# A change to a kernel

A Trainium2 kernel in Tile for eight cores. Each change is traced through the code before it is run; then its result is given, and at the end why.

## The inputs

From the reference program:

~~~python
D_MODEL = 1024
BATCH = 1
SEQ = 128
DEPTH = 1
DEC_BATCH = 1
DEC_SEQ = 1024
PAST_LEN = 128
GRID_W = 64
N_HEADS_A = 8
HEAD_K = 128
HEAD_V = 128
D_A = N_HEADS_A * HEAD_V
N_GROUPS_B = 4
GROUP_B = 128
D_B = N_GROUPS_B * GROUP_B
CHUNK = 32
EPS = 1e-6
SPLITS = (D_A, 2 * D_A, 3 * D_A, 4 * D_A, 5 * D_A, 5 * D_A + D_B, 5 * D_A + 2 * D_B,
          5 * D_A + 2 * D_B + D_MODEL)
D_IN = 5 * D_A + 2 * D_B + 2 * D_MODEL
kernel_name = "hgrn2_fnet_gated_diffusion_step"
_drawn_inputs = setup_float32
def setup_float32(seed: int = 0) -> dict:
    key = jax.random.key(0)
    ks = jax.random.split(key, 16)
    D = D_MODEL
    f32 = jnp.float32
    return {
        "x_prompt": jax.random.normal(ks[0], (BATCH, SEQ, D), f32),
        "x_sample": jax.random.normal(ks[1], (DEC_BATCH, DEC_SEQ, D), f32),
        "state_hgrn": 0.3 * jax.random.normal(ks[2], (DEC_BATCH, DEPTH, 2, N_HEADS_A, HEAD_K, HEAD_V), f32),
        "c": jax.random.normal(ks[3], (DEC_BATCH, D), f32),
        "c_ctx": jax.random.normal(ks[4], (D,), f32),
        "norm_w": 1.0 + 0.01 * jax.random.normal(ks[5], (DEPTH, D), f32),
        "w_ada": 0.5 * D ** -0.5 * jax.random.normal(ks[6], (DEPTH, D, 3 * D), f32),
        "b_ada": 0.02 * jax.random.normal(ks[7], (DEPTH, 3 * D), f32),
        "w_in": D ** -0.5 * jax.random.normal(ks[8], (DEPTH, D, D_IN), f32),
        "lb_raw": 0.5 * jax.random.normal(ks[9], (DEPTH, 2, D_A), f32),
        "gnorm_w": 1.0 + 0.01 * jax.random.normal(ks[10], (DEPTH, D_A), f32),
        "w_pa": D_A ** -0.5 * jax.random.normal(ks[11], (DEPTH, D_A, D), f32),
        "w_pb": D_B ** -0.5 * jax.random.normal(ks[12], (DEPTH, D_B, D), f32),
        "w_o": D ** -0.5 * jax.random.normal(ks[13], (DEPTH, D, D), f32),
        "final_norm_w": 1.0 + 0.01 * jax.random.normal(ks[14], (D,), f32),
    }
def setup_float32(seed=0):
    import zlib
    import numpy as np
    out = dict(_drawn_inputs(seed))
    spreads = {}
    factors = {'state_hgrn': 200.0, 'norm_w': 16.872, 'gnorm_w': 200.0, 'final_norm_w': 179.858}
    for name, (base, spread) in spreads.items():
        noise = np.random.default_rng([zlib.crc32(name.encode()), seed]).standard_normal(out[name].shape)
        drawn = base * np.exp(spread * noise) if base else spread * noise
        out[name] = __import__('jax').numpy.asarray(drawn.astype(out[name].dtype))
    for name, factor in factors.items():
        out[name] = (out[name] * factor).astype(out[name].dtype)
    return out
def setup_inputs():
    return {k: jnp.asarray(v).astype(jnp.bfloat16) for k, v in setup_float32(0).items()}
~~~

## The kernel

This version passes the check below. Parts that the changes do not touch are left out, as marked.

~~~python
import numpy as np
import ml_dtypes
import concourse.bass as bass
from concourse import mybir
from concourse.libnrt import PhysicalAddress
from concourse.replica_groups import get_dma_mask_from_physical, logical_to_physical_core_id
BF = mybir.dt.bfloat16
F32 = mybir.dt.float32
U8 = mybir.dt.uint8
AF = mybir.ActivationFunctionType
ALU = mybir.AluOpType
ALL = ("core_a", "core_b", "hbm")
EPS = 1e-6
T = 1152
NCH = 9
GROUPS = [list(range(8))]
# ... lines 17 to 23 left out
def _tables():
# ... lines 25 to 29 left out
        return np.concatenate([np.sin(a), np.cos(a)], axis=-1).astype(bf)
    def dft(n, scale):
        j = np.arange(n)
        a = 2 * np.pi * ((j[:, None] * j[None, :]) % n) / n
        return (np.cos(a) * scale), (np.sin(a) * scale)
    cl, sl = dft(1024, 1 / 32.0)
    cp, sp = dft(128, 1 / np.sqrt(128.0))
    cc, sc = dft(128, 1 / np.sqrt(128.0))
    chan = np.concatenate(
# ... lines 39 to 50 stand in the diff
    fl[:, 0:513] = cl[:, 0:513]
    fl[:, 520:1032] = sl[:, 0:512]
    return {
        "posr": emb(16),
        "posc": np.tile(emb(64), (2, 1)),
# ... lines 56 to 63 left out
def _arms(tc):
    for arm in tc.SwitchCoreId([mybir.EngineType.Pool], n=128):
        me = arm.logical % 8
        phys = [logical_to_physical_core_id(arm.logical - me + r, arm.node_id_4, trn_type="TRN2") for r in range(8)]
        yield me, [PhysicalAddress.from_phys(p) for p in phys], [get_dma_mask_from_physical(arm.pa.phys, p) for p in phys]
def split_engines(me, legal):
    free = 0xFFFF
    masks = {}
# ... lines 72 to 74 left out
        masks[r] = sum(got)
        free &= ~masks[r]
    return masks
def exchange(tc, cc, sem, pieces):
    for me, pa, legal in _arms(tc):
        masks = split_engines(me, legal)
        cc.remote_dma_fused(
            [
                bass.RemoteDMATransfer(
                    dma_engine_mask=masks[r],
                    pieces=[
                        ([bass.Src(src)], [bass.Dst(dst, rid=pa[r].rid, pnc=pa[r].pnc, write_sem=sem.sem)])
                        for src, dst in pieces(me, r)
                    ],
                )
                for r in range(8)
            ]
        )
def kernel(tc, ins, outs):
    nc = tc.nc
    pid = nc.partition_id()
    tab = {k: nc.inline_tensor(v, name="tab_" + k) for k, v in _tables().items()}
# ... lines 97 to 101 left out
    with ExitStack() as es:
        sb = es.enter_context(tc.sbuf_pool(name="sb", bufs=1))
        wk = es.enter_context(tc.sbuf_pool(name="wk", bufs=2))
        px_cm = tc.sbuf_pool(name="px", bufs=1)
        px = px_cm.__enter__()
        ps = es.enter_context(tc.psum_pool(name="ps", bufs=4))
        def bank(shape, dt=F32, tag="s"):
            return ps.tile(shape, dt, tag=tag, name="bank")
        onesm = sb.tile([128, 128], BF, name="onesm")
# ... lines 111 to 117 left out
        xt = sb.tile([128, 1024], BF, name="xt")
        rown = px.tile([128, 512], BF, name="rown")
        nc.sync.dma_start(out=xt[:], in_=xs_d[0].rearrange("(h r i) f -> h r i f", h=2, r=8)[:, bass.ds(pid, 1)])
        nc.sync.dma_start(
            out=rown[:],
            in_=tab["posr"][:, :].rearrange("(h r) f -> h r f", h=2)[:, bass.ds(pid, 1), :].broadcast_to([2, 64, 512]),
# ... lines 124 to 140 stand in the diff
            t = wbig[:, i, :].rearrange("p (k c) -> p k c", c=128)
            c0 = 0
            d = None
            for col, n in segs:
                d = nc.sync.dma_start(
                    out=t[:, :, c0 : c0 + n], in_=w_in[0, :, bass.ds(col, n)].rearrange("(k p) c -> p k c", p=128)
# ... lines 147 to 167 stand in the diff
            pt = bank([128, 8, 128], BF)
            for k in range(8):
                nc.tensor.transpose(pt[:, k, :], xn[:, k * 128 : k * 128 + 128], ident[:])
# ... lines 171 to 238 stand in the diff
        w_za, _ = wseg(5, (pid * 128 + 4096, 128))
        w_ga, _ = wseg(6, (pid * 128 + 6144, 128))
        w_gb, _ = wseg(7, (pid * 128 + 7168, 128))
        s0 = sb.tile([128, 2, 128], BF, name="s0")
        nc.sync.dma_start(out=s0[:], in_=ins["state_hgrn"][0, 0, :, 0].rearrange("d c v -> c d v"))
        chan = sb.tile([128, 128], BF, name="chan")
        nc.sync.dma_start(out=chan[:], in_=tab["chan"][bass.ds(pid % 2, 1), :, :].rearrange("a p c -> p (a c)"))
        px_cm.__exit__(None, None, None)
        pf_cm = tc.sbuf_pool(name="pf", bufs=1, reuse_waits="tile")
        pf = pf_cm.__enter__()
        fl = pf.tile([128, 8, 1040], BF, name="fl")
        cp = sb.tile([128, 256], BF, name="cp")
        gn_b = sb.tile([128, 1], BF, name="gn_b")
# ... lines 252 to 258 stand in the diff
                for k in range(8):
                    r = ht[:, k, t0 : t0 + n]
                    o = p[:, 0:n]
                    if perm:
                        r = r.rearrange("p (c j s) -> p c s j", j=4, s=32)
                        o = o.rearrange("p (c s j) -> p c s j", j=4, s=32)
                    nc.tensor.matmul(o, w[:, k, :], r, start=k == 0, stop=k == 7)
                evac(p[:, 0:n], t0, n)
        qs = sb.tile([128, T], BF, name="qs")
        f_f = sb.tile([128, T], F32, name="f_f")
        f_b = sb.tile([128, T], F32, name="f_b")
        g_f = sb.tile([128, T], BF, name="g_f")
        g_b = sb.tile([128, T], BF, name="g_b")
        ks_f = sb.tile([128, T], BF, name="ks_f")
        ks_b = sb.tile([128, T], BF, name="ks_b")
        qp_f = sb.tile([128, T], BF, name="qp_f")
        qp_b = sb.tile([128, T], BF, name="qp_b")
        ksum = sb.tile([128, T], BF, name="ksum")
        za = sb.tile([128, T], BF, name="za")
        zb = sb.tile([64, T], BF, name="zb")
        ut = sb.tile([128, T], BF, name="ut")
        vt = sb.tile([128, 9, 128], BF, name="vt")
        vtp = sb.tile([128, 9, 128], BF, name="vtp")
        ya_a = sb.tile([128, 8, 80], BF, name="ya_a")
        ya_b = sb.tile([128, 8, 64], BF, name="ya_b")
        yb = sb.tile([64, 8, 144], BF, name="yb")
        gates = sb.tile([128, 8, 2, 144], BF, name="gates")
        def by_token_owner(t, t0):
            return {0: t[:, :, 0:64], 512: t[:, :, 80:144], 1024: t[:, :, 64:80]}[t0]
        def as3(ap, t0):
            return ap.rearrange("p (s t) -> p s t", s=8)
        def silu_evac(dst):
            def f(p, t0, n):
                sg = wk.tile([128, 512], BF, name="sg")
                nc.scalar.activation(sg[:, 0:n], p, AF.Sigmoid)
                nc.vector.tensor_mul(dst[:, t0 : t0 + n], sg[:, 0:n], p)
            return f
        def forget_evac(f_, g_, k_):
            def f(p, t0, n):
                nc.scalar.activation(f_[:, t0 : t0 + n], p, AF.Sigmoid)
                nc.scalar.activation(k_[:, t0 : t0 + n], p, AF.Sigmoid, scale=-1.0)
                nc.vector.tensor_copy(g_[:, t0 : t0 + n], f_[:, t0 : t0 + n])
            return f
        def gate_evac(comp):
            def f(p, t0, n):
                nc.scalar.activation(by_token_owner(gates[:, :, comp, :], t0), as3(p, t0), AF.Sigmoid)
            return f
        def uz_evac(p, t0, n):
            nc.scalar.copy(ut[64:128, t0 : t0 + n], p[64:128])
# ... lines 308 to 317 stand in the diff
                    return bass.RemoteDMATransfer(
                        dma_engine_mask=mask,
                        srcs=[bass.Src(a) for a in src_dst[:1]],
                        dsts=[bass.Dst(src_dst[1] if src_dst else None, rid=pa[r].rid, pnc=pa[r].pnc, write_sem=cc.sems[0].sem)],
                    )
# ... lines 323 to 325 left out
            cc.wait_inc(cc.sems[0], 30, acquire=[ut[0:64]])
        nc.vector.tensor_copy(fl[0:1, 0, 0:1], ut[0:1, 0:1])
        nc.sync.dma_start(out=fl[:], in_=tab["fl"][:, :].rearrange("(k p) c -> p k c", p=128))
        nc.sync.dma_start(out=cp[:], in_=tab["cp"][:, :])
        xpown = pf.tile([16, 1024], BF, name="xpown")
        nc.sync.dma_start(out=xpown[:], in_=xp_d[0, bass.ds(pid * 16, 16), :])
        fnw = pf.tile([128, 1024], BF, name="fnw")
# ... lines 333 to 473 stand in the diff
            p = bank([128, 8, 128], BF)
            for n in range(8):
                nc.tensor.transpose(p[:, n, :], kk[:, n * 128 : n * 128 + 128], ident[:])
            nc.tensor.transpose(pk8[:, d, :], kk[:, 1024:1152], ident[:])
            cp_ = (nc.scalar.copy, nc.vector.tensor_copy)[d]
# ... lines 479 to 481 left out
        stf = [s0[:, 0, :], s0[:, 1, :]]
        newst = sb.tile([128, 2, 128], BF, name="newst")
        for g in range(4):
            p = bank([128, 2, 2, 128])
            for i in range(2):
                st = 2 * g + i
                for d in range(2):
                    n = 8 if st == 7 else st if d == 0 else 7 - st
                    nc.tensor.matmul(p[:, i, d, :], kt[d][:, n, :], vtp[:, n, :], start=True, stop=True)
            for i in range(2):
                st = 2 * g + i
                if st == 7:
                    nc.scalar.copy(newst[:], p[:, i])
# ... lines 495 to 509 stand in the diff
            if nn == 128:
                b = bank([128, 2, 128], tag=tag)
                p, pq = b[:, 0, :], b[:, 1, :]
            else:
                p, pq = bank([128, 512], tag=tag), bank([128, 512], tag=tag)
# ... lines 515 to 525 left out
            r1 = wk.tile([128, 512], F32, name="r1")
            nc.scalar.activation(r1[:, 0:nn], pq[:, 0:nn], AF.Ln, bias=epsc[:])
            nc.scalar.activation(r1[:, 0:nn], r1[:, 0:nn], AF.Exp, scale=-0.5)
            o1 = wk.tile([128, 512], BF, name="o1")
            nc.vector.scalar_tensor_tensor(o1[:, 0:nn], p[:, 0:nn], gn[:], r1[:, 0:nn], op0=ALU.mult, op1=ALU.mult)
# ... lines 531 to 565 stand in the diff
            nc.tensor.transpose(p[:, k, :], xt[:, k * 128 : k * 128 + 128], ident[:])
        nc.scalar.copy(xot[:, :, 0:64], p[:, :, 0:64])
        nc.scalar.copy(xot[:, :, 80:144], p[:, :, 64:128])
        p = bank([128, 8, 16], BF)
        for k in range(8):
            nc.tensor.transpose(p[:, k, :], xpown[:, k * 128 : k * 128 + 128], ident[0:16, 0:16])
        nc.scalar.copy(xot[:, :, 64:80], p[:])
        rcg = sb.tile([128, 8, 2, 144], BF, name="rcg")
        stall = sb.tile([128, 8, 2, 128], BF, name="stall")
        rca_a = sb.tile([128, 8, 80], BF, name="rca_a")
        rca_b = sb.tile([128, 8, 64], BF, name="rca_b")
        rcb = sb.tile([128, 4, 144], BF, name="rcb")
        with tc.collective(
# ... lines 579 to 589 stand in the diff
            cc.wait_inc(cc.sems[2], 16, acquire=[rca_a[:]])
            cc.wait_inc(cc.sems[3], 16, acquire=[rca_b[:]])
            cc.wait_inc(cc.sems[4], 16, acquire=[rcb[:]])
        gtb = f_f[:].rearrange("p (q c) -> p q c", c=144)
        for v, c0, n in ((0, 0, 64), (1, 64, 16), (0, 80, 64)):
# ... lines 595 to 597 left out
            nc.sync.dma_start(out=wo[:, k, :], in_=ins["w_o"][0, k * 128 : k * 128 + 128, :])
        mg = ks_f[:].rearrange("p (q c) -> p q c", c=144)
        m1 = ks_b[:].rearrange("p (q c) -> p q c", c=144)
        m2 = g_f[:].rearrange("p (q c) -> p q c", c=144)
        z = g_b[:].rearrange("p (q c) -> p q c", c=144)
# ... lines 603 to 608 stand in the diff
                for d in range(4):
                    w0 = (d0 + d) * 128
                    for k in range(8):
# ... lines 612 to 628 stand in the diff
                p = bank([128, 4, n])
                for d in range(4):
                    w0 = (d0 + d) * 128
                    for k in range(8):
                        nc.tensor.matmul(p[:, d, :], wo[:, k, w0 : w0 + 128], mg[:, k, c0 : c0 + n], start=k == 0, stop=k == 7)
                sl = (slice(None), slice(d0, d0 + 4), slice(c0, c0 + n))
                nc.vector.tensor_mul(z[sl], p[:], gtb[sl])
                nc.vector.tensor_add(z[sl], z[sl], xot[sl])
            p = bank([128, 1024], BF, tag="p")
            for k in range(8):
                nc.tensor.transpose(p[0:n, k * 128 : k * 128 + 128], z[:, k, c0 : c0 + n], ident[:])
            junk = wk.tile([128, 1024], BF, name="junk")
            s2 = wk.tile([128, 1], F32, name="s2")
            nc.scalar.activation(junk[0:n, :], p[0:n, :], AF.Square, accum_out=s2[0:n, :])
            zf = wk.tile([128, 1024], BF, name="xn")
            nc.vector.tensor_mul(zf[0:n, :], p[0:n, :], fnw[0:n, :])
            s3 = wk.tile([128, 1], F32, name="s3")
# ... lines 646 to 656 stand in the diff
        def to_rank0(cc, near, far, src, dst):
            for me, pa, legal in _arms(tc):
                if me:
                    cc.remote_dma_fused(
                        [
                            bass.RemoteDMATransfer(
                                dma_engine_mask=legal[0],
                                srcs=[bass.Src(src)],
                                dsts=[bass.Dst(dst[:, me], rid=pa[0].rid, pnc=pa[0].pnc, write_sem=(near if me < 4 else far).sem)],
# ... lines 666 to 668 left out
                else:
                    cc.wait_entry_barrier(synchronizes=[dst])
                    cc.wait_inc(near, sum(bin(legal[r]).count("1") for r in range(1, 4)), acquire=[dst[:, 1:4]])
                    cc.wait_inc(far, sum(bin(legal[r]).count("1") for r in range(4, 8)), acquire=[dst[:, 4:8]])
        with tc.collective(replica_groups=GROUPS, shared_outs=[ysall_a, ysall_b], sems=4) as cc:
            to_rank0(cc, cc.sems[0], cc.sems[1], ys_a[:], ysall_a)
            out_proj(80, 64, ys_b)
            to_rank0(cc, cc.sems[2], cc.sems[3], ys_b[:], ysall_b)
# ... lines 677 to 690 left out
~~~

## The check

Each version is built for the chip and then run in the instruction-level simulator with its race detector on. The run must end, and the outputs must be finite and agree with the reference within bounds. A version can fail by a data race, a semaphore race, a deadlock, NaN or inf, wrong values, a read of memory that it has not written, or a refusal by the build. The simulator fills memory that was never written with NaN and refuses most reads of bytes that still belong to an earlier tile. Tile gives a tile its slot at its first write; tiles of one tag take their slots in the order in which the code first writes them, while other ready work may be reordered; a deadlock over slots is found when the kernel is built.

## Change 1, to the kernel above

~~~diff
--- before.py
+++ after.py
@@ -39,12 +39,12 @@
         [cc.reshape(128, 2, 64), -sc.reshape(128, 2, 64)], axis=2
     ).transpose(1, 0, 2)
     s = np.arange(32)
-    masks = np.zeros((6, 32, 32), np.uint8)
+    masks = np.zeros((11, 32, 32), np.uint8)
     masks[0] = np.eye(32)
     for i, m in enumerate((1, 2, 4, 8, 16)):
         same = (s[:, None] // (2 * m)) == (s[None, :] // (2 * m))
-        diff = (s[:, None] // m) != (s[None, :] // m)
-        masks[i + 1] = same & diff
+        masks[2 * i + 1] = same & (s[:, None] // m < s[None, :] // m)
+        masks[2 * i + 2] = same & (s[:, None] // m > s[None, :] // m)
     masks = np.tile(masks.transpose(1, 0, 2), (4, 1, 1))
     chan = np.stack([np.concatenate([chan[e][64 * (1 - e) : 64 * (2 - e)], chan[e][64 * e : 64 * e + 64]]) for e in range(2)])
     fl = np.zeros((1024, 1040))
@@ -124,17 +124,17 @@
         )
         posc = sb.tile([128, 512], BF, name="posc")
         nc.scalar.dma_start(out=posc[:], in_=tab["posc"][:, :])
-        cvec = sb.tile([16, 128], BF, name="cvec")
-        nc.scalar.dma_start(out=cvec[0:8, :], in_=ins["c"][0, :].rearrange("(k p) -> k p", p=128))
-        nc.scalar.dma_start(out=cvec[8:16, :], in_=ins["c_ctx"][:].rearrange("(k p) -> k p", p=128))
         ident = sb.tile([128, 128], BF, name="ident")
-        nc.sync.dma_start(out=ident[:], in_=tab["ident"][:, :])
+        nc.scalar.dma_start(out=ident[:], in_=tab["ident"][:, :])
+        cvec = sb.tile([24, 128], BF, name="cvec")
+        for i, row in enumerate((ins["c"][0, :], ins["c_ctx"][:], ins["norm_w"][0, :])):
+            nc.scalar.dma_start(out=cvec[8 * i : 8 * i + 8, :], in_=row.rearrange("(k p) -> k p", p=128))
+        bada = sb.tile([1, 384], BF, name="bada")
+        nc.sync.dma_start(out=bada[:], in_=ins["b_ada"][:, :])
         wada = px.tile([128, 8, 384], BF, name="wada")
         wada_d = ins["w_ada"][0].rearrange("(k p) m -> p k m", p=128)
         nc.sync.dma_start(out=wada[:, 0:4], in_=wada_d[:, 0:4])
         nc.sync.dma_start(out=wada[:, 4:8], in_=wada_d[:, 4:8])
-        bada = sb.tile([1, 384], BF, name="bada")
-        nc.sync.dma_start(out=bada[:], in_=ins["b_ada"][:, :])
         xp = px.tile([128, 1024], BF, name="xp")
         wbig = sb.tile([128, 8, 1024], BF, name="wbig")
         def wseg(i, *segs):
@@ -147,21 +147,32 @@
                 )
                 c0 += n
             return t, d
-        w_ff, _ = wseg(0, (pid * 128 + 1024, 128))
+        w_q, _ = wseg(0, (pid * 128, 128))
         identf = sb.tile([16, 16], F32, name="identf")
         nc.sync.dma_start(out=identf[:], in_=tab["identf"][:, :])
-        nw_b = sb.tile([128, 8], BF, name="nw_b")
-        nc.sync.dma_start(out=nw_b[:], in_=ins["norm_w"][0, :].rearrange("(k p) -> p k", p=128))
         nc.sync.dma_start(out=xp[:], in_=xp_d[0])
         pw = bank([128, 128], tag="p")
-        for _ in range(44):
-            nc.tensor.matmul(pw[:], onesm[:], onesm[:], start=True, stop=True)
-        def normed(x, name):
+        def spin(n):
+            for _ in range(n):
+                nc.tensor.matmul(pw[:], onesm[:], onesm[:], start=True, stop=True)
+        spin(36)
+        pc = bank([128, 24], BF)
+        tc.keep_in_program_order(nc.tensor.transpose(pc[:], cvec[:], ident[0:24, 0:24]))
+        csig = sb.tile([128, 16], F32, name="csig")
+        nc.scalar.activation(csig[:], pc[:, 0:16], AF.Sigmoid)
+        csil = sb.tile([128, 8, 2], BF, name="csil")
+        nw_b = sb.tile([128, 8], F32, name="nw_b")
+        spin(14)
+        def normed(x, name, first=()):
             junk = wk.tile([128, 1024], BF, name="junk")
-            ss = sb.tile([128, 1], F32, name="ss_" + name)
-            nc.scalar.activation(junk[:], x[:], AF.Square, accum_out=ss[:])
+            ss = sb.tile([128, 2], F32, name="ss_" + name)
+            for h in (1, 0):
+                nc.scalar.activation(
+                    junk[:, h * 512 : h * 512 + 512], x[:, h * 512 : h * 512 + 512], AF.Square, accum_out=ss[:, h : h + 1]
+                )
             rstd = sb.tile([128, 1], F32, name="rstd_" + name)
-            nc.vector.tensor_scalar(rstd[:], ss[:], 1.0 / 1024, EPS, op0=ALU.mult, op1=ALU.add)
+            nc.vector.tensor_add(rstd[:], ss[:, 0:1], ss[:, 1:2])
+            nc.vector.tensor_scalar(rstd[:], rstd[:], 1.0 / 1024, EPS, op0=ALU.mult, op1=ALU.add)
             nc.gpsimd.tensor_tensor(rstd[:], rstd[:], nhalf[:, 0:1], op=ALU.pow)
             xn = wk.tile([128, 1024], BF, name="xn")
             nc.vector.tensor_scalar(xn[:], x[:], rstd[:], None, op0=ALU.mult)
@@ -171,68 +182,72 @@
             return pt
         nc.vector.tensor_add(xt[:, 512:1024], xt[:, 512:1024], posc[:])
         nc.vector.tensor_add(xt[:, 0:512], xt[:, 0:512], rown[:])
-        pt = normed(xt, "s")
-        xg = px.tile([128, 8, 128], BF, name="xg")
-        nc.vector.tensor_copy(xg[:, 0:4], pt[:, 0:4])
-        nc.scalar.copy(xg[:, 4:8], pt[:, 4:8])
-        xall = px.tile([128, 8, 8, 128], BF, name="xall")
-        pc = bank([128, 16], BF)
-        nc.tensor.transpose(pc[:], cvec[:], ident[0:16, 0:16])
-        csig = sb.tile([128, 16], F32, name="csig")
-        nc.scalar.activation(csig[:], pc[:], AF.Sigmoid)
-        csil = sb.tile([128, 8, 2], BF, name="csil")
         nc.vector.tensor_mul(
-            csil[:].rearrange("p k v -> p v k"), csig[:].rearrange("p (v k) -> p v k", v=2), pc[:].rearrange("p (v k) -> p v k", v=2)
+            csil[:].rearrange("p k v -> p v k"),
+            csig[:].rearrange("p (v k) -> p v k", v=2),
+            pc[:, 0:16].rearrange("p (v k) -> p v k", v=2),
         )
-        pm = bank([2, 384])
-        for k in range(8):
-            nc.tensor.matmul(pm[:], csil[:, k, :], wada[:, k, :], start=k == 0, stop=False)
+        nc.vector.tensor_copy(nw_b[:], pc[:, 16:24])
         ones1 = sb.tile([1, 2], BF, name="ones1")
         nc.vector.memset(ones1[:], 1.0)
-        nc.tensor.matmul(pm[:], ones1[:], bada[:], start=False, stop=True)
+        pm = bank([2, 384], tag="p")
+        nc.tensor.matmul(pm[:], ones1[:], bada[:], start=True, stop=False)
+        for k in range(4):
+            nc.tensor.matmul(pm[:], csil[:, k, :], wada[:, k, :], start=False, stop=False)
+        pt = normed(xt, "s")
+        xg = px.tile([128, 2, 8, 64], BF, name="xg")
+        nc.vector.tensor_copy(xg[:, 0], pt[:, :, 0:64])
+        nc.scalar.copy(xg[:, 1], pt[:, :, 64:128])
+        xall = px.tile([128, 2, 8, 8, 64], BF, name="xall")
+        for k in range(4, 8):
+            nc.tensor.matmul(pm[:], csil[:, k, :], wada[:, k, :], start=False, stop=k == 7)
         mrow = sb.tile([2, 384], F32, name="mrow")
         nc.scalar.copy(mrow[:], pm[:])
+        spin(36)
         mall = sb.tile([16, 384], F32, name="mall")
-        with tc.collective(replica_groups=GROUPS, shared_outs=[mall[:], xall[:]], sems=2) as cc:
-            i0 = cc.remote_dma_broadcast_einops(mall[:], mrow[:], remote_sem=cc.sems[0], repeat="R p c -> S (R p) c")
-            i1 = cc.remote_dma_broadcast_einops(xall[:], xg[:], remote_sem=cc.sems[1], repeat="R p k t -> S p R k t")
-            cc.wait_inc(cc.sems[0], i0, acquire=[mall[:]])
-            cc.wait_inc(cc.sems[1], i1, acquire=[xall[:]])
-        pmt = bank([128, 3, 16])
+        with tc.collective(replica_groups=GROUPS, shared_outs=[mall[:], xall[:]], sems=3) as cc:
+            i0 = cc.remote_dma_broadcast_einops(xall[:, 0], xg[:, 0], remote_sem=cc.sems[0], repeat="R p k t -> S p R k t")
+            i1 = cc.remote_dma_broadcast_einops(mall[:], mrow[:], remote_sem=cc.sems[1], repeat="R p c -> S (R p) c")
+            i2 = cc.remote_dma_broadcast_einops(xall[:, 1], xg[:, 1], remote_sem=cc.sems[2], repeat="R p k t -> S p R k t")
+            nc.gpsimd.tensor_copy(wbig[0:1, 1, 0:1], mrow[0:1, 0:1])
+            cc.wait_inc(cc.sems[0], i0, acquire=[xall[:, 0]])
+            cc.wait_inc(cc.sems[1], i1, acquire=[mall[:]])
+            cc.wait_inc(cc.sems[2], i2, acquire=[xall[:, 1]])
+        pmt = bank([128, 3, 16], tag="p")
         for j in range(3):
             nc.tensor.transpose(pmt[:, j, :], mall[:, j * 128 : j * 128 + 128], identf[:])
         modt = sb.tile([128, 2, 24], F32, name="modt")
+        amul = sb.tile([128, 2, 8], F32, name="amul")
         for v in range(2):
             nc.vector.tensor_copy(
                 modt[:, v, :].rearrange("p (r j) -> p j r", j=3), pmt[:].rearrange("p j (r v) -> p j r v", v=2)[:, :, :, v]
             )
-        amul = sb.tile([128, 2, 8], F32, name="amul")
-        for v in range(2):
             nc.vector.scalar_tensor_tensor(
                 amul[:, v, :], modt[:, v, 8:16], 1.0, nw_b[:], op0=ALU.add, op1=ALU.mult
             )
         ht = sb.tile([128, 8, T], BF, name="ht")
         pp = normed(xp, "p")
-        for k in range(8):
-            nc.vector.tensor_scalar(
-                ht[:, k, 1024:1152], pp[:, k, :], amul[:, 1, k : k + 1], modt[:, 1, k : k + 1], op0=ALU.mult, op1=ALU.add
-            )
-        for h in range(2):
+        def modulate(h):
             for k in range(8):
-                src = xall[:, :, k, h * 64 : h * 64 + 64]
+                src = xall[:, h, :, k, :]
                 dst = ht[:, k, h * 512 : h * 512 + 512].rearrange("p (r i) -> p r i", r=8)
                 sc, sh = amul[:, 0, k : k + 1], modt[:, 0, k : k + 1]
                 if k in (2, 5):
                     nc.scalar.activation(dst, src, AF.Identity, bias=sh, scale=sc)
                 else:
                     nc.vector.tensor_scalar(dst, src, sc, sh, op0=ALU.mult, op1=ALU.add)
-        nc.vector.tensor_copy(wbig[0:1, 1, 0:1], xall[0:1, 0, 0, 0:1])
-        w_fb, gate = wseg(1, (pid * 128 + 2048, 128))
+        modulate(0)
+        for k in range(8):
+            nc.vector.tensor_scalar(
+                ht[:, k, 1024:1152], pp[:, k, :], amul[:, 1, k : k + 1], modt[:, 1, k : k + 1], op0=ALU.mult, op1=ALU.add
+            )
+        modulate(1)
+        w_ff, gate = wseg(1, (pid * 128 + 1024, 128))
         es.enter_context(tc.issue_after(gate.ins))
-        w_q, _ = wseg(2, (pid * 128, 128))
+        w_fb, _ = wseg(2, (pid * 128 + 2048, 128))
         w_uz, _ = wseg(3, (pid * 64 + 5632, 64), (pid * 64 + 5120, 64))
         w_v, _ = wseg(4, (pid * 128 + 3072, 128))
-        masks = sb.tile([128, 6, 32], U8, name="masks")
+        masks = sb.tile([128, 11, 32], U8, name="masks")
         nc.sync.dma_start(out=masks[:], in_=tab["masks"][:, :, :])
         perm = sb.tile([128, 128], BF, name="perm")
         nc.sync.dma_start(out=perm[:], in_=tab["perm"][:, :])
@@ -252,7 +267,7 @@
         nc.sync.dma_start(out=gn_b[:], in_=ins["gnorm_w"][0, :].unsqueeze(1))
         wpb = sb.tile([128, 4, 1024], BF, name="wpb")
         wpa = sb.tile([128, 8, 1024], BF, name="wpa")
-        spans = ((0, 512), (512, 512), (1024, 128))
+        spans = ((0, 512), (1024, 128), (512, 512))
         def proj(w, evac, perm=False, only=None):
             for t0, n in spans if only is None else (spans[only],):
                 p = bank([128, 512], tag="p")
@@ -308,10 +323,125 @@
             sg = wk.tile([128, 512], BF, name="sg")
             nc.scalar.activation(sg[0:64, 0:n], p[0:64], AF.Sigmoid)
             nc.vector.tensor_mul(zb[:, t0 : t0 + n], sg[0:64, 0:n], p[0:64])
+        proj(w_q, silu_evac(qs), True)
         proj(w_ff, forget_evac(f_f, g_f, ks_f), True)
-        proj(w_fb, forget_evac(f_b, g_b, ks_b), True)
-        proj(w_q, silu_evac(qs), True)
-        proj(w_uz, uz_evac)
+        def proj_v(c0):
+            n = min(4, 9 - c0)
+            p = bank([128, 4, 128], tag="p")
+            for j in range(n):
+                for k in range(8):
+                    nc.tensor.matmul(
+                        p[:, j, :], ht[:, k, (c0 + j) * 128 : (c0 + j) * 128 + 128], w_v[:, k, :], start=k == 0, stop=k == 7
+                    )
+            nc.scalar.copy(vt[:, c0 : c0 + n, :], p[:, 0:n, :])
+            p = bank([128, 4, 128], tag="p")
+            nc.tensor.matmul(p[:, 0:n, :], perm[:], vt[:, c0 : c0 + n, :], start=True, stop=True)
+            nc.scalar.copy(vtp[:, c0 : c0 + n, :], p[:, 0:n, :])
+        attd = sb.tile([128, 9, 32], BF, name="attd")
+        attf = sb.tile([128, 9, 128], BF, name="attf")
+        nc.gpsimd.memset(attd[:], 0.0)
+        def blk(t, n, j):
+            return t[:, n * 128 : n * 128 + 128].rearrange("p (s j) -> p j s", j=4)[:, j, :]
+        def half(t, n, j):
+            return t[:, n * 128 : n * 128 + 128].rearrange("p (s j) -> p j s", j=4)[:, 2 * j : 2 * j + 2, :]
+        def chunk(t, n):
+            return t[:, n * 128 : n * 128 + 128].rearrange("p (s j) -> p j s", j=4)
+        def place(idx, p):
+            nc.vector.copy_predicated(attd[:], masks[:, idx, :].unsqueeze(1).broadcast_to([128, 9, 32]), p[:])
+        def views(m):
+            nbh = 16 // m if m <= 16 else 1
+            if m <= 16:
+                return (
+                    lambda t: t[:].rearrange("p (b h i j) -> p h b i j", h=2, i=m, j=4),
+                    lambda t: t[:].rearrange("p (b h j) -> p h b j", h=2, j=4),
+                    lambda a: a.unsqueeze(2).broadcast_to([128, 9 * nbh, m, 4]),
+                )
+            if m == 32:
+                return (
+                    lambda t: t[:].rearrange("p (n s c h) -> p h n s c", h=2, c=2, s=32),
+                    lambda t: t[:].rearrange("p (n c h) -> p h n c", h=2, c=2),
+                    lambda a: a.unsqueeze(2).broadcast_to([128, 9, 32, 2]),
+                )
+            return (
+                lambda t: t[:].rearrange("p (n s h i) -> p h n s i", h=2, i=2, s=32),
+                lambda t: t[:].rearrange("p (n h) -> p h n", h=2),
+                lambda a: a.unsqueeze(2).unsqueeze(3).broadcast_to([128, 9, 32, 2]),
+            )
+        fs, gs, kss, qps = (f_f, f_b), (g_f, g_b), (ks_f, ks_b), (qp_f, qp_b)
+        tob = [{}, {}]
+        tot = [None, None]
+        levels = (1, 2, 4, 8, 16, 32, 64)
+        def totals(d):
+            nc.vector.tensor_mul(qps[d][:], qs[:], gs[d][:])
+            cur = fs[d]
+            tob[d][1] = gs[d]
+            for m in levels:
+                nb = T // (2 * m)
+                _, tv, _ = views(m)
+                v = tv(cur)
+                nt = sb.tile([128, nb], F32, name=f"tot{d}_{m}")
+                nsh = nt[:] if m == 64 else nt[:].rearrange("p (b j) -> p b j", j=4 if m <= 16 else 2)
+                nc.gpsimd.tensor_mul(nsh, v[:, 0], v[:, 1])
+                cur = nt
+                if m < 64:
+                    tob[d][2 * m] = sb.tile([128, nb], BF, name=f"tob{d}_{m}")
+                    nc.scalar.copy(tob[d][2 * m][:], nt[:])
+            tot[d] = cur
+        def level(d, li):
+            m = levels[li]
+            kk, qq = kss[d], qps[d]
+            hq = 1 - d
+            if m <= 16:
+                p = bank([128, 9, 32])
+                side = lambda a: a.rearrange("p (b h i) -> p h b i", h=2, i=m)[:, hq]
+                for n in range(NCH):
+                    for j in range(4):
+                        nc.tensor.matmul(
+                            side(p[j * 32 : j * 32 + 32, n, :]), blk(kk, n, j), side(blk(qq, n, j)), start=True, stop=True
+                        )
+            elif m == 32:
+                p = bank([128, 9, 32])
+                for n in range(NCH):
+                    for j in (d, d + 2):
+                        nc.tensor.matmul(p[j * 32 : j * 32 + 32, n, :], blk(kk, n, j), blk(qq, n, j ^ 1), start=True, stop=True)
+                for j in (d, d + 2):
+                    eng = nc.scalar.copy if j < 2 else nc.vector.tensor_copy
+                    eng(attf[j * 32 : j * 32 + 32, :, (j ^ 1) * 32 : (j ^ 1) * 32 + 32], p[j * 32 : j * 32 + 32])
+            else:
+                for n0, nn in ((0, 8), (8, 1)):
+                    p = bank([128, 8, 64])
+                    for n in range(n0, n0 + nn):
+                        for j in (2 * d, 2 * d + 1):
+                            nc.tensor.matmul(
+                                p[j * 32 : j * 32 + 32, n - n0, :], blk(kk, n, j), half(qq, n, hq), start=True, stop=True
+                            )
+                    eng = nc.scalar.copy if d else nc.vector.tensor_copy
+                    eng(attf[d * 64 : d * 64 + 64, n0 : n0 + nn, hq * 64 : hq * 64 + 64], p[d * 64 : d * 64 + 64, 0:nn])
+            lr, tv, bc = views(m)
+            kv, qv, t = lr(kk), lr(qq), tv(tob[d][m])
+            nc.vector.tensor_mul(kv[:, 1 - hq], kv[:, 1 - hq], bc(t[:, hq]))
+            nc.vector.tensor_mul(qv[:, hq], qv[:, hq], bc(t[:, 1 - hq]))
+            if m <= 16:
+                place(2 * li + 1 + d, p)
+        nc.gpsimd.tensor_copy(ksum[:], ks_f[:])
+        totals(0)
+        za_ = lambda i: proj(w_za, silu_evac(za), only=i)
+        ga_ = lambda i: proj(w_ga, gate_evac(0), only=i)
+        gb_ = lambda i: proj(w_gb, gate_evac(1), only=i)
+        uz_ = lambda i: proj(w_uz, uz_evac, only=i)
+        fb_ = lambda i: proj(w_fb, forget_evac(f_b, g_b, ks_b), True, only=i)
+        fb_(0)
+        level(0, 0)
+        fb_(1)
+        fb_(2)
+        level(0, 1)
+        totals(1)
+        nc.vector.tensor_add(ksum[:], ksum[:], ks_b[:])
+        uz_(0)
+        level(0, 2)
+        level(1, 0)
+        uz_(1)
+        uz_(2)
         with tc.collective(replica_groups=GROUPS, shared_outs=[ut[0:64]], sems=1) as cc:
             for me, pa, legal in _arms(tc):
                 def to(r, mask, *src_dst):
@@ -333,141 +463,32 @@
         nc.sync.dma_start(out=fnw[:], in_=ins["final_norm_w"][:].unsqueeze(0).broadcast_to([128, 1024]))
         nc.sync.dma_start(out=wpa[:], in_=ins["w_pa"][0].rearrange("(k p) c -> p k c", p=128))
         nc.sync.dma_start(out=wpb[:], in_=ins["w_pb"][0].rearrange("(k p) c -> p k c", p=128))
-        def proj_v(c0):
-            n = min(4, 9 - c0)
-            p = bank([128, 4, 128], tag="p")
-            for j in range(n):
-                for k in range(8):
-                    nc.tensor.matmul(
-                        p[:, j, :], ht[:, k, (c0 + j) * 128 : (c0 + j) * 128 + 128], w_v[:, k, :], start=k == 0, stop=k == 7
-                    )
-            nc.scalar.copy(vt[:, c0 : c0 + n, :], p[:, 0:n, :])
-            p = bank([128, 4, 128], tag="p")
-            nc.tensor.matmul(p[:, 0:n, :], perm[:], vt[:, c0 : c0 + n, :], start=True, stop=True)
-            nc.scalar.copy(vtp[:, c0 : c0 + n, :], p[:, 0:n, :])
-        nc.vector.tensor_mul(qp_f[:], qs[:], g_f[:])
-        nc.vector.tensor_mul(qp_b[:], qs[:], g_b[:])
-        nc.vector.tensor_add(ksum[:], ks_f[:], ks_b[:])
-        attd = sb.tile([128, 9, 32], BF, name="attd")
-        attf = sb.tile([128, 9, 128], BF, name="attf")
-        nc.gpsimd.memset(attd[:], 0.0)
-        def blk(t, n, j):
-            return t[:, n * 128 : n * 128 + 128].rearrange("p (s j) -> p j s", j=4)[:, j, :]
-        def half(t, n, j):
-            return t[:, n * 128 : n * 128 + 128].rearrange("p (s j) -> p j s", j=4)[:, 2 * j : 2 * j + 2, :]
-        def chunk(t, n):
-            return t[:, n * 128 : n * 128 + 128].rearrange("p (s j) -> p j s", j=4)
-        def diag_level(idx, kk, qq):
-            p = bank([128, 9, 32])
-            for n in range(NCH):
-                for j in range(4):
-                    nc.tensor.matmul(p[j * 32 : j * 32 + 32, n, :], blk(kk, n, j), blk(qq, n, j), start=True, stop=True)
-            return lambda: nc.vector.copy_predicated(
-                attd[:], masks[:, idx, :].unsqueeze(1).broadcast_to([128, 9, 32]), p[:]
-            )
-        fill = [lambda i=i: proj(w_za, silu_evac(za), only=i) for i in range(3)]
-        fill += [lambda i=i: proj(w_ga, gate_evac(0), only=i) for i in range(2)]
-        fill += [lambda c0=c0: proj_v(c0) for c0 in (0, 4, 8)]
-        fill += [lambda: proj(w_ga, gate_evac(0), only=2)]
-        fill += [lambda i=i: proj(w_gb, gate_evac(1), only=i) for i in range(3)]
-        late = diag_level(0, ksum, qs)
-        tot_f, tot_b = f_f, f_b
-        tob_f, tob_b = g_f, g_b
-        for li, m in enumerate((1, 2, 4, 8, 16, 32, 64)):
-            nb = T // (2 * m)
-            if m <= 16:
-                nbh = 16 // m
-                def lr(t):
-                    v = t[:].rearrange("p (b h i j) -> p h b i j", h=2, i=m, j=4)
-                    return v[:, 0], v[:, 1]
-                def tv(t):
-                    v = t[:].rearrange("p (b h j) -> p h b j", h=2, j=4)
-                    return v[:, 0], v[:, 1]
-                def bc(a):
-                    return a.unsqueeze(2).broadcast_to([128, 9 * nbh, m, 4])
-            elif m == 32:
-                def lr(t):
-                    v = t[:].rearrange("p (n s c h) -> p h n s c", h=2, c=2, s=32)
-                    return v[:, 0], v[:, 1]
-                def tv(t):
-                    v = t[:].rearrange("p (n c h) -> p h n c", h=2, c=2)
-                    return v[:, 0], v[:, 1]
-                def bc(a):
-                    return a.unsqueeze(2).broadcast_to([128, 9, 32, 2])
-            else:
-                def lr(t):
-                    v = t[:].rearrange("p (n s h i) -> p h n s i", h=2, i=2, s=32)
-                    return v[:, 0], v[:, 1]
-                def tv(t):
-                    v = t[:].rearrange("p (n h) -> p h n", h=2)
-                    return v[:, 0], v[:, 1]
-                def bc(a):
-                    return a.unsqueeze(2).unsqueeze(3).broadcast_to([128, 9, 32, 2])
-            qf_l, qf_r = lr(qp_f)
-            qb_l, qb_r = lr(qp_b)
-            kf_l, kf_r = lr(ks_f)
-            kb_l, kb_r = lr(ks_b)
-            if m <= 16:
-                qc = wk.tile([128, T], BF, name="qc")
-                kc = wk.tile([128, T], BF, name="kc")
-                qc_l, qc_r = lr(qc)
-                kc_l, kc_r = lr(kc)
-                nc.vector.tensor_copy(qc_r, qf_r)
-                nc.scalar.copy(qc_l, qb_l)
-                nc.vector.tensor_copy(kc_l, kf_l)
-                nc.scalar.copy(kc_r, kb_r)
-                late, now = diag_level(li + 1, kc, qc), late
-            elif m == 32:
-                p32 = bank([128, 9, 32])
-                for n in range(NCH):
-                    for j in range(4):
-                        kk, qq = (ks_f, qp_f) if j % 2 == 0 else (ks_b, qp_b)
-                        nc.tensor.matmul(p32[j * 32 : j * 32 + 32, n, :], blk(kk, n, j), blk(qq, n, j ^ 1), start=True, stop=True)
-                for j in range(4):
-                    eng = nc.scalar.copy if j % 2 else nc.vector.tensor_copy
-                    eng(attf[j * 32 : j * 32 + 32, :, (j ^ 1) * 32 : (j ^ 1) * 32 + 32], p32[j * 32 : j * 32 + 32])
-            else:
-                for n0, nn in ((0, 8), (8, 1)):
-                    p64 = bank([128, 8, 64])
-                    for n in range(n0, n0 + nn):
-                        for j in range(4):
-                            kk, qq = (ks_f, qp_f) if j < 2 else (ks_b, qp_b)
-                            nc.tensor.matmul(
-                                p64[j * 32 : j * 32 + 32, n - n0, :], blk(kk, n, j), half(qq, n, 1 - j // 2), start=True, stop=True
-                            )
-                    for j in range(2):
-                        eng = nc.scalar.copy if j % 2 else nc.vector.tensor_copy
-                        eng(
-                            attf[j * 64 : j * 64 + 64, n0 : n0 + nn, (j ^ 1) * 64 : (j ^ 1) * 64 + 64],
-                            p64[j * 64 : j * 64 + 64, 0:nn],
-                        )
-            tf_l, tf_r = tv(tot_f)
-            tb_l, tb_r = tv(tot_b)
-            hf_l, hf_r = tv(tob_f)
-            hb_l, hb_r = tv(tob_b)
-            nc.vector.tensor_mul(qf_r, qf_r, bc(hf_l))
-            nc.vector.tensor_mul(qb_l, qb_l, bc(hb_r))
-            nc.vector.tensor_mul(kf_l, kf_l, bc(hf_r))
-            nc.vector.tensor_mul(kb_r, kb_r, bc(hb_l))
-            ntf = sb.tile([128, nb], F32, name=f"totf{m}")
-            ntb = sb.tile([128, nb], F32, name=f"totb{m}")
-            nsh = lambda t: t[:] if m == 64 else t[:].rearrange("p (b j) -> p b j", j=4 if m <= 16 else 2)
-            nc.gpsimd.tensor_mul(nsh(ntf), tf_l, tf_r)
-            nc.gpsimd.tensor_mul(nsh(ntb), tb_l, tb_r)
-            tot_f, tot_b = ntf, ntb
-            if m < 64:
-                tob_f = sb.tile([128, nb], BF, name=f"tobf{m}")
-                tob_b = sb.tile([128, nb], BF, name=f"tobb{m}")
-                nc.scalar.copy(tob_f[:], ntf[:])
-                nc.scalar.copy(tob_b[:], ntb[:])
-            if m <= 16:
-                now()
-            elif m == 32:
-                late()
-            for _ in range({1: 2, 2: 1, 4: 1, 8: 1, 32: 1, 64: 2}.get(m, 0)):
-                fill.pop(0)()
+        level(0, 3)
+        level(1, 1)
+        p = bank([128, 9, 32])
+        for n in range(NCH):
+            for j in range(4):
+                nc.tensor.matmul(p[j * 32 : j * 32 + 32, n, :], blk(ksum, n, j), blk(qs, n, j), start=True, stop=True)
+        place(0, p)
+        ga_(0)
+        level(0, 4)
+        level(1, 2)
+        proj_v(0)
+        level(0, 5)
+        level(1, 3)
+        proj_v(4)
+        proj_v(8)
+        level(0, 6)
+        level(1, 4)
+        ga_(1)
+        ga_(2)
+        level(1, 5)
         for j in range(4):
             nc.scalar.copy(attf[j * 32 : j * 32 + 32, :, j * 32 : j * 32 + 32], attd[j * 32 : j * 32 + 32])
+        gb_(0)
+        level(1, 6)
+        gb_(1)
+        gb_(2)
         kt = (g_f[:].rearrange("p (n c) -> p n c", c=128), g_b[:].rearrange("p (n c) -> p n c", c=128))
         pk8 = bank([128, 2, 128], BF)
         for d, kk in enumerate((ks_f, ks_b)):
@@ -495,15 +516,43 @@
                     continue
                 for d in range(2):
                     n, nxt = (st, st + 1) if d == 0 else (7 - st, 6 - st)
-                    tot = (tot_f, tot_b)[d]
+                    totd = tot[d]
                     cur = wk.tile([128, 128], F32, name=f"st{d}")
                     nc.vector.scalar_tensor_tensor(
-                        cur[:], stf[d], tot[:, n : n + 1], p[:, i, d, :], op0=ALU.mult, op1=ALU.add
+                        cur[:], stf[d], totd[:, n : n + 1], p[:, i, d, :], op0=ALU.mult, op1=ALU.add
                     )
                     nc.scalar.copy(stb[:, d, nxt, :], cur[:])
                     stf[d] = cur[:]
-        while fill:
-            fill.pop(0)()
+        for i in range(3):
+            za_(i)
+        uc = qs[:].rearrange("p (n c) -> p n c", c=128)
+        for c0 in (0, 4, 8):
+            n = min(4, 9 - c0)
+            p = bank([128, 4, 128], tag="p")
+            for j in range(n):
+                nc.tensor.matmul(p[:, j, :], ut[:, (c0 + j) * 128 : (c0 + j) * 128 + 128], chan[:], start=True, stop=True)
+            nc.scalar.copy(uc[:, c0 : c0 + n, :], p[:, 0:n, :])
+        peo = bank([128, 512], tag="p")
+        pe_, po_ = peo[0:64], peo[64:128]
+        p5 = bank([64, 129], tag="p")
+        for i in range(8):
+            st, sp = i == 0, i == 7
+            nc.tensor.matmul(pe_, uc[:, i, 0:64], fl[:, i, 0:512], start=st, stop=sp)
+            nc.tensor.matmul(po_, uc[:, i, 64:128], fl[:, i, 520:1032], start=st, stop=sp)
+        for i in range(8):
+            st, sp = i == 0, i == 7
+            nc.tensor.matmul(p5[:, 128:129], uc[:, i, 0:64], fl[:, i, 512:513], start=st, stop=sp)
+        nc.tensor.matmul(p5[:, 0:128], uc[:, 8, 0:64], cp[:, 0:128], start=True, stop=False)
+        nc.tensor.matmul(p5[:, 0:128], uc[:, 8, 64:128], cp[:, 128:256], start=False, stop=True)
+        osb = pf.tile([64, 512], F32, name="osb")
+        nc.scalar.copy(osb[:], po_)
+        yf = ksum[0:64]
+        nc.vector.tensor_add(yf[:, 0:512], pe_, osb[:])
+        nc.vector.tensor_sub(yf[:, 513:1024], peo[0:64, 511:0:-1], osb[:, 511:0:-1])
+        nc.scalar.copy(yf[:, 512:513], p5[:, 128:129])
+        nc.scalar.copy(yf[:, 1024:1152], p5[:, 0:128])
+        for t0, n in spans:
+            nc.vector.tensor_mul(by_token_owner(yb, t0), as3(zb[:, t0 : t0 + n], t0), as3(yf[:, t0 : t0 + n], t0))
         gn = sb.tile([128, 1], F32, name="gn")
         nc.vector.tensor_copy(gn[:], gn_b[:])
         def head_out(t0, nn, dst, tag):
@@ -531,35 +580,8 @@
             nc.vector.tensor_mul(dst, as3(o1[:, 0:nn], t0), as3(za[:, t0 : t0 + nn], t0))
         tc.keep_in_program_order(nc.scalar.preload_act_table_set("natural_log_exp_and_others"))
         head_out(1024, 128, ya_a[:, :, 64:80], "s")
-        head_out(0, 512, ya_a[:, :, 0:64], "s")
-        uc = qs[:].rearrange("p (n c) -> p n c", c=128)
-        for c0 in (0, 4, 8):
-            n = min(4, 9 - c0)
-            p = bank([128, 4, 128], tag="p")
-            for j in range(n):
-                nc.tensor.matmul(p[:, j, :], ut[:, (c0 + j) * 128 : (c0 + j) * 128 + 128], chan[:], start=True, stop=True)
-            nc.scalar.copy(uc[:, c0 : c0 + n, :], p[:, 0:n, :])
-        pe_ = bank([64, 512], tag="p")
-        for i in range(8):
-            nc.tensor.matmul(pe_[:], uc[:, i, 0:64], fl[:, i, 0:512], start=i == 0, stop=i == 7)
-        po_ = bank([64, 512], tag="p")
-        p5 = bank([64, 129], tag="p")
-        for i in range(8):
-            st, sp = i == 0, i == 7
-            nc.tensor.matmul(po_[:], uc[:, i, 64:128], fl[:, i, 520:1032], start=st, stop=sp)
-            nc.tensor.matmul(p5[:, 128:129], uc[:, i, 0:64], fl[:, i, 512:513], start=st, stop=sp)
-        nc.tensor.matmul(p5[:, 0:128], uc[:, 8, 0:64], cp[:, 0:128], start=True, stop=False)
-        nc.tensor.matmul(p5[:, 0:128], uc[:, 8, 64:128], cp[:, 128:256], start=False, stop=True)
-        osb = pf.tile([64, 512], F32, name="osb")
-        nc.scalar.copy(osb[:], po_[:])
-        yf = ksum[0:64]
-        nc.vector.tensor_add(yf[:, 0:512], pe_[:], osb[:])
-        nc.vector.tensor_sub(yf[:, 513:1024], pe_[:, 511:0:-1], osb[:, 511:0:-1])
-        nc.scalar.copy(yf[:, 512:513], p5[:, 128:129])
-        nc.scalar.copy(yf[:, 1024:1152], p5[:, 0:128])
-        for t0, n in spans:
-            nc.vector.tensor_mul(by_token_owner(yb, t0), as3(zb[:, t0 : t0 + n], t0), as3(yf[:, t0 : t0 + n], t0))
-        head_out(512, 512, ya_b[:], "p")
+        head_out(0, 512, ya_a[:, :, 0:64], "p")
+        head_out(512, 512, ya_b[:], "s")
         xot = pf.tile([128, 8, 144], BF, name="xot")
         p = bank([128, 8, 128], BF)
         for k in range(8):
@@ -579,11 +601,11 @@
             replica_groups=GROUPS, shared_outs=[rcg[:], stall[:], rca_a[:], rca_b[:], rcb[:]], sems=5
         ) as cc:
             exchange(tc, cc, cc.sems[0], lambda me, r: [(gates[:, r], rcg[:, me])])
-            exchange(tc, cc, cc.sems[2], lambda me, r: [(ya_a[:, r], rca_a[:, me])])
-            exchange(tc, cc, cc.sems[3], lambda me, r: [(ya_b[:, r], rca_b[:, me])])
             exchange(
                 tc, cc, cc.sems[4], lambda me, r: [(yb[:, r], rcb[64 * (me % 2) : 64 * (me % 2) + 64, me // 2])]
             )
+            exchange(tc, cc, cc.sems[2], lambda me, r: [(ya_a[:, r], rca_a[:, me])])
+            exchange(tc, cc, cc.sems[3], lambda me, r: [(ya_b[:, r], rca_b[:, me])])
             inc = cc.remote_dma_broadcast_einops(stall[:], newst[:], remote_sem=cc.sems[1], repeat="R p d v -> S p R d v")
             cc.wait_inc(cc.sems[0], 16, acquire=[rcg[:]])
             cc.wait_inc(cc.sems[1], inc, acquire=[stall[:]])
@@ -603,6 +625,14 @@
         ys_a = sb.tile([80, 1024], BF, name="ys_a")
         ys_b = sb.tile([64, 1024], BF, name="ys_b")
         halves = ((0, 80, rca_a, ys_a), (80, 64, rca_b, ys_b))
+        def merge_b():
+            for d0, dn in ((0, 3), (3, 3), (6, 2)):
+                p = bank([128, 3, 144], tag="p")
+                for d in range(dn):
+                    w0 = (d0 + d) * 128
+                    for k in range(4):
+                        nc.tensor.matmul(p[:, d, :], wpb[:, k, w0 : w0 + 128], rcb[:, k, :], start=k == 0, stop=k == 3)
+                nc.vector.tensor_mul(m2[:, d0 : d0 + dn, :], rcg[:, d0 : d0 + dn, 1, :], p[:, 0:dn])
         def merge_a(c0, n, rca):
             for d0 in (0, 4):
                 p = bank([128, 4, n])
@@ -612,17 +642,6 @@
                         nc.tensor.matmul(p[:, d, :], wpa[:, k, w0 : w0 + 128], rca[:, k, :], start=k == 0, stop=k == 7)
                 sl = (slice(None), slice(d0, d0 + 4), slice(c0, c0 + n))
                 nc.vector.tensor_mul(m1[sl], rcg[:, d0 : d0 + 4, 0, c0 : c0 + n], p[:])
-        def merge_b(c0, n):
-            for d0 in (0, 4):
-                p = bank([128, 4, n], tag="p")
-                for d in range(4):
-                    w0 = (d0 + d) * 128
-                    for k in range(4):
-                        nc.tensor.matmul(
-                            p[:, d, :], wpb[:, k, w0 : w0 + 128], rcb[:, k, c0 : c0 + n], start=k == 0, stop=k == 3
-                        )
-                sl = (slice(None), slice(d0, d0 + 4), slice(c0, c0 + n))
-                nc.vector.tensor_mul(m2[sl], rcg[:, d0 : d0 + 4, 1, c0 : c0 + n], p[:])
                 nc.vector.tensor_add(mg[sl], m1[sl], m2[sl])
         def out_proj(c0, n, y):
             for d0 in (0, 4):
@@ -646,11 +665,10 @@
             nc.vector.tensor_scalar(s3[0:n, :], s2[0:n, :], 1.0 / 1024, EPS, op0=ALU.mult, op1=ALU.add)
             nc.gpsimd.tensor_tensor(s3[0:n, :], s3[0:n, :], nhalf[0:n, 0:1], op=ALU.pow)
             nc.vector.tensor_scalar(y[:], zf[0:n, :], s3[0:n, :], None, op0=ALU.mult)
+        merge_b()
         merge_a(0, 80, rca_a)
+        out_proj(0, 80, ys_a)
         merge_a(80, 64, rca_b)
-        merge_b(0, 80)
-        out_proj(0, 80, ys_a)
-        merge_b(80, 64)
         tc.keep_in_program_order(nc.vector.tensor_copy(stall[0:1, 0, 0, 0:1], stall[0:1, 0, 0, 0:1]))
         ysall_a = ht[0:80, :, 0:1024]
         ysall_b = wpa[0:64]
~~~

### Trace

1. The diff, hunk by hunk.
 - Tables: `masks` goes from 6 to 11 planes, the identity and one per level `m <= 16` and direction.
 - Loads: `ident` moves to the scalar queue; `cvec` becomes [24,128] and takes `norm_w`; `bada` loads earlier; `wseg(0)` now holds `w_q`.
 - Prologue: `spin`, `pc` [128,24], `ss` with two columns, `pm` on tag "p" in two halves, `xg`/`xall` split by halves.
 - First collective: three sems and a gpsimd copy into `wbig[0:1,1,0:1]`.
 - `modulate(h)`, weight order, `spans` order, masks tile [128,11,32].
 - Level code: `totals(d)`, `level(d, li)` in place, no `qc`/`kc`; projections interleaved before and after the ut collective.
 - DFT block: `peo` [128,512] holds both `pe_` and `po_`; moved before `head_out`.
 - `head_out` tags; exchange order; `merge_b` in three groups over 144 columns; `merge_a` adds.

2. Masks. For m, plane `2i+1` is same block and s//m < t//m (row is key s, column is query t, since `matmul(p, blk(kk), blk(qq))` puts kk on output partitions). `place(2 * li + 1 + d, p)` with li=0, d=0 takes plane 1: key left, query right, the forward direction. d=1 takes plane 2: key right, query left. Last: li=4, d=1 gives 10, inside 11. The u8 array tiles to (128,11,32), matching the tile. `hq = 1 - d`: forward scales queries in h=1, `kv[:, 0]`. The old code had `qf_r *= hf_l` and `kf_l *= hf_r`. New: `kv[:,0] *= t[:,1]`, `qv[:,1] *= t[:,0]`. Backward: `kv[:,1] *= t[:,0]`, `qv[:,0] *= t[:,1]`, as the old `kb_r *= hb_l` and `qb_l *= hb_r`. This agrees.

3. Level matmul writes only half the query columns: `side(p[...])` is the hq half, taken by `"p (b h i) -> p h b i"` on a [32,32] AP, leaving a [32, 16/m, m] view. Does `copy_predicated` read the other columns of `p`, never written? `place` passes `p[:]`, all [128,9,32], while only the columns with h=hq were written. The instruction streams every element of `p[:]`, half of it unwritten in this tile. Tag "s" has 4 bufs, and "p" 4, so 8 banks. The simulator refuses most reads of bytes still belonging to an earlier tile, and fills never-written memory with NaN. The decision turns on whether the unselected elements of a predicated copy count as reads.

4. Testing that question. The instruction's operand `p[:]` covers 288 fp32 columns per partition; 144 were written. For `level(0,0)`, m=1, written columns are t odd; even columns are not. The mask plane 1 is nonzero only where t//1 > s//1 in the same pair, so odd t: every selected element was written. For plane 2 selected t is even, h=0=hq. So values are correct if unselected elements are discarded, and wrong nowhere. But the read of the operand takes in bytes that this tile never wrote. Did the passing code contain such a read elsewhere? The old `diag_level` wrote all 32 columns per block, so none there. `pk8`, `pc` and `pmt` are fully written. In `proj_v(8)` only `p[:, 0:n]` is read. At m=64 with nn=1 the eng copies `p[d*64:..., 0:nn]`, restricted to written bytes; at m=32 `p[j * 32 : j * 32 + 32]` for j in (d,d+2), the written ones. The author restricts each of these reads, whereas `place` cannot.

5. Which earlier bytes lie there? At `level(0,0)` the tag "s" tiles before it are, in order: `pc` (tag s), `pt` and `pp`; `pw`, `pm` and `pmt` are on "p". So `level(0,0)`'s tile is the fourth "s" tile, placed in a slot never used if slots rotate; bytes never written there would be NaN, and in PSUM the unwritten columns have no written bit. `level(0,1)` is the fifth, taking the slot of `pc`, whose 48 bytes per partition are old data of an earlier tile. The NaN of the first case lies only under a zero mask, so a value path through the select leaves `attd` finite, but an operand check on the read sees the unwritten bytes first. The printed code gives no write of those columns.

6. The rest of the level order. `level(0,0)` needs `tob[0][1]=g_f` and `qp_f`, both written in `totals(0)`; `ksum` copies `ks_f` on gpsimd before `level(0,0)` scales `ks_f` in place, and adds `ks_b` before `level(1,0)`. The addition follows `fb_(2)`. `totals(1)` also precedes `level(1,0)`. `place(0)` reads `ksum` and `qs` before `uc` overwrites `qs`. `totals` computes `cur=fs[d]` products: level m=1 reads f, m=2 the tot. `tob[d][2*m]` for m<64 gives keys to 64. `level(d,6)` uses tob[64]. These close.

7. `attd` order: `place` calls for 0..4 and both directions all precede the `attf` diagonal copies, which follow `level(1,5)`; planes are disjoint. `attf` off-diagonals: m=32 d=0 writes j=0,2 into columns (j^1); d=1 writes j=1,3. m=64: d=0 rows 0:64 into columns 64:128. All 16 blocks get covered.

8. Prologue. `cvec[8*i...]` fills 24 rows, `ident[0:24,0:24]` suits. `pc[:,16:24]` is the `norm_w` transpose, written to F32 `nw_b`. `pc` bf16 reads use even offsets. `pm` starts with `ones1` x `bada`, start=True, then k=0..7, stop at 7; other matmuls between go to other banks (`pt`, and `pw` on its own "p" slot), so the group is undisturbed. `spin(36)` after `pm` writes `pw`, which is still live: "p" holds `pw`, `pm`, then `pmt`; no slot cycle. `ss` halves both written before the add.

9. First collective. `xg[:,0]` broadcast with "R p k t -> S p R k t" fits `xall[:,0]` = [128,8,8,64]. Three sems and three waits match. The gpsimd copy into `wbig[0:1,1,0:1]` is read by nobody; it precedes `wseg(1)`'s DMA, a write-after-write Tile tracks. `modulate` reads `xall[:, h, :, k, :]` = [128,8,64], the destination shape. Spans order maps `only`=1 to 1024; every projection runs all three indices.

10. DFT: `peo` holds two groups in one bank, partitions 0:64 and 64:128. The Trainium skill's PSUM page gives zero regions per bank and quadrant, so interleaved starts in distinct quadrants are independent. `p5` column 128 accumulates fully, then columns 0:128 start, which clears bits only, after that group ended. `osb[64]` copies from partitions 64:128 to 0:64, with `nc.scalar`, start 64 to 0; `pe_` slices are APs and `nc.vector.tensor_add(yf, pe_, osb)` has one PSUM input. Lengths: 511 each.

11. End. Each exchange keeps its own semaphore. `merge_b` p is [128,3,144], 1728 bytes, under 2 KiB; groups 3+3+2 cover 8, and rcb is awaited. `merge_a` now adds `m2` after `merge_b`, and `out_proj(80,...)` stays in the final collective after `merge_a(80)`. This closes.

12. Weighing. Everything but one access closes by a printed line. The remaining one is `place`, whose `p[:]` spans columns that `side(...)` left unwritten in that tile, ten times over, on every schedule. The selected elements are all written, so values would be right if a masked element is not counted as read; but the operand as given covers them, and the check refuses most reads of bytes never written or left by an earlier tile. Whether the predicated copy is checked by operand or by mask is not printed; the operand reading is the more direct one. The forecast is a refused read of unwritten PSUM at `level(0, 0)` or the next level.

Verdict before the run: it reads memory that it has not written, or goes out of bounds (chance of passing: 42 in 100).

### Result

The version read memory that it had not written, or went out of bounds.

~~~text
concourse.bass_interp.WorkerFailure: Worker process crashed during simulation: 1 (exit code 1), 2 (exit code 1), 3 (exit code 1), 4 (exit code 1), 5 (exit code 1), 6 (exit code 1), 7 (exit code 1), 8 (exit code 1)
Worker 1 raised RuntimeError: Attempt to read data for psum tensor bank_503 (id: 14) accessed memory that's partially uninitialized
(The other workers' errors are in this exception's `raised`, and on stderr.)
~~~

## Trying a fix

Step 3 found it: `bank_503`, "partially uninitialized", is a PSUM `bank` tile that fits `place` reading `p[:]`, 288 columns, 144 written through `side`. The matmul output must cover what `place` reads. Writing all 32 query columns supplies this at every `m <= 16` level; the masks still select the direction.

~~~diff
--- before.py
+++ after.py
@@ -394,10 +394,7 @@
             if m <= 16:
                 p = bank([128, 9, 32])
-                side = lambda a: a.rearrange("p (b h i) -> p h b i", h=2, i=m)[:, hq]
                 for n in range(NCH):
                     for j in range(4):
-                        nc.tensor.matmul(
-                            side(p[j * 32 : j * 32 + 32, n, :]), blk(kk, n, j), side(blk(qq, n, j)), start=True, stop=True
-                        )
+                        nc.tensor.matmul(p[j * 32 : j * 32 + 32, n, :], blk(kk, n, j), blk(qq, n, j), start=True, stop=True)
             elif m == 32:
                 p = bank([128, 9, 32])
~~~

Four blocks of 32 partitions times 9 times 32 columns now fill all of `p[:]` before `place` reads it. The added columns lie under zero mask entries, so selected values stay the same, and the in-place `qv` scaling still follows the matmul reads. The tile keeps its 1152 bytes and its bank. The printed partial reads elsewhere stay inside written bytes. The remaining risk is a race or a value fault in the many reordered parts that this early stop hid. Chance of passing: 85 in 100.

The patched version passed the check.

The run confirms that filling all of `p[:]` cures the fault, and no second fault showed. It does not show which `place` stopped the first run, and the patched version was not run on a chip. Every element that the masks select was written before the patch too, so the patch leaves the values that `place` puts in `attd` as they were and serves to satisfy the check. The patch adds no order. It gives up the halved query columns of the matmuls for `m <= 16`. The in-place levels per direction stay. Narrowing `attd`, the mask and `p` inside `place` to the `hq` half is another place to mend, untried.

## Why change 1 failed

The rule comes from the message and the check: a read is refused when its operand covers PSUM bytes that were not all written, whether or not a mask discards them. Before the change, `diag_level` wrote every column of each block, with both directions joined in `qc` and `kc`, so its `copy_predicated` could take `p[:]` whole.

On a chip the unselected elements should not reach `attd`, since they lie under zero mask entries, and every selected column was written by a `start=True` matmul; harm looks unlikely but was not run.

The trace in hindsight. Steps 3, 4 and 12 decided it. The results settle the doubt left open in step 12: the operand is checked, not the mask, since every selected element was already written and the patched version, which adds unselected ones alone, passes. Step 4 goes too far where it says that `place` cannot restrict its read: its destination, mask and source could all be cut to the `hq` half. Step 5's count holds: `pc`, `pt` and `pp` are the "s" tiles before `level(0,0)`, since the projections take tag "p", and the 48 bytes of `pc` are its 24 bf16 columns. Step 9 holds too: no printed line reads that element of `wbig` before the DMA of `wseg(1)` overwrites it.

To carry over. When a change narrows what a matmul writes in a PSUM tile, check that every later operand that reads the tile, a predicated copy's source included, covers only columns that some instruction has written in that tile, not in an earlier one, since this checker counts the operand and not the mask. Either narrow the operand or write the rest.
